# A change to a kernel

A Trainium2 kernel in raw Bass. Each change is traced through the code before it is run; then its result is given, and at the end why.

## The inputs

From the reference program:

~~~python
D_MODEL = 2048
BATCH = 1
SEQ = 256
DEPTH = 2
DEC_BATCH = 8
DEC_SEQ = 8
PAST_LEN = 2048
PAGE_SIZE = 128
HEAD_DIM = 64
A_DIM = D_MODEL // 4
B_DIM = D_MODEL // 4
C_DIM = D_MODEL // 2
A_HEADS = A_DIM // HEAD_DIM
B_HEADS = B_DIM // HEAD_DIM
C_Q_HEADS = C_DIM // HEAD_DIM
C_KV_HEADS = 2
C_GROUP = C_Q_HEADS // C_KV_HEADS
MIX_DIM = A_DIM + B_DIM + C_DIM
C_KV_DIM = C_KV_HEADS * HEAD_DIM
A_BRANCHES = ((128, 1), (512, 4), (2048, 16))
A_MAX_WINDOW = 2048
C_WINDOW = 128
BLOCK = 128
ROPE_THETA = 500000.0
ROPE_DIM = HEAD_DIM // 4
B_DECAY_LORA = 96
B_AAA_LORA = 96
B_GATE_LORA = 64
B_COLS = 3 * B_DIM + B_DECAY_LORA + B_AAA_LORA + B_GATE_LORA
IN_COLS = 3 * A_DIM + B_COLS + C_DIM + 2 * C_KV_DIM
IN_SPLITS = (A_DIM, 2 * A_DIM, 3 * A_DIM, 3 * A_DIM + B_COLS, 3 * A_DIM + B_COLS + C_DIM, 3 * A_DIM + B_COLS + C_DIM + C_KV_DIM)
B_SPLITS = (B_DIM, 2 * B_DIM, 3 * B_DIM, 3 * B_DIM + B_DECAY_LORA, 3 * B_DIM + B_DECAY_LORA + B_AAA_LORA)
~~~

The reference program's inputs, by name, type and shape:

~~~text
x_prompt: float32 [1, 256, 2048]
x_sample: float32 [8, 8, 2048]
cache_a_k: float32 [2, 8, 2048, 8, 64]
cache_a_v: float32 [2, 8, 2048, 8, 64]
cache_c_k: float32 [2, 8, 128, 2, 64]
cache_c_v: float32 [2, 8, 128, 2, 64]
state_b_wkv: float32 [2, 8, 8, 64, 64]
state_b_shift: float32 [2, 8, 1792]
g_mix: float32 [2, 2048]
w_in: float32 [2, 2048, 4608]
w_out: float32 [2, 2048, 2048]
b_mu: float32 [2, 1792]
b_w0: float32 [2, 512]
b_w2: float32 [2, 96, 512]
b_a0: float32 [2, 512]
b_a2: float32 [2, 96, 512]
b_g2: float32 [2, 64, 512]
b_k_k: float32 [2, 512]
b_k_a: float32 [2, 512]
b_r_k: float32 [2, 512]
b_lnx_w: float32 [2, 512]
b_lnx_b: float32 [2, 512]
c_sink: float32 [2, 2, 8]
g_ffn: float32 [2, 2048]
w_gate: float32 [2, 2048, 5632]
w_up: float32 [2, 2048, 5632]
w_down: float32 [2, 5632, 2048]
g_final: float32 [2048]
~~~

## The kernel

This version passes the check below. Parts that the changes do not touch are left out, as marked.

~~~python
import math
from contextlib import ExitStack
import numpy as np
import concourse.bass as bass
from concourse import mybir
ALU = mybir.AluOpType
ACT = mybir.ActivationFunctionType
AX_X = mybir.AxisListType.X
F32 = mybir.dt.float32
F32R = mybir.dt.float32r
P = 128
D = 2048
DEPTH = 2
SEQ = 256
NB = 8
TS = 8
NS = NB * TS
TOK = SEQ + NS
KT = D // P
HD = 64
DFF = 5632
FC = 11
NCH = DFF // P // FC
PAST = 2048
B_COLS = 1792
LORA_W, LORA_A, LORA_G = 96, 96, 64
SCALE = HD ** -0.5
NEG = -1.0e30
DECAY = -math.exp(-0.5)
GN_EPS = 64e-5
QA, KA, VA, BR, QC, KC, VC = 0, 4, 8, 12, 26, 34, 35
NP_TILES = 36
G_MIX, G_FFN, MU, W0, A0, KK, KA_, RK_, LNW, LNB, G_FIN, N_PAR = 0, 16, 32, 46, 50, 54, 58, 62, 66, 70, 74, 90
LEVELS = (2, 4, 8, 16, 32)
FFN = [("gu", 0)] + [x for c in range(1, NCH) for x in (("gu", c), ("down", c - 1))] + [("down", NCH - 1)]
def constants():
    parts, at = [], {}
    def put(name, a):
        a = np.asarray(a, np.float64).reshape(a.shape[0], -1)
        full = np.zeros((P, a.shape[1]))
        full[:a.shape[0]] = a
        at[name] = (sum(x.shape[1] for x in parts), a.shape[1])
        parts.append(full)
# ... lines 44 to 55 left out
    pos = np.concatenate([np.arange(SEQ), np.tile(PAST + np.arange(TS), NB)]).astype(np.float32)
# ... lines 57 to 64 left out
    def branches(dist):
        n = ((dist >= 0) & (dist <= 128)) * 1 + ((dist >= 0) & (dist <= 512) & (dist % 4 == 0)) * 1
        n = n + ((dist >= 0) & (dist <= 2048) & (dist % 16 == 0)) * 1
        return np.where(n > 0, np.log(np.maximum(n, 1)), NEG)
    def window(dist):
        return np.where((dist >= 0) & (dist <= 128), 0.0, NEG)
# ... lines 71 to 79 left out
    def own_of(seq, f):
        return np.where(seq == key[None, :] // TS, f(dist), NEG)
# ... lines 82 to 87 left out
    def pair(size):
        return ((s // (2 * size) == c // (2 * size)) & (s // size % 2 == 0) & (c // size % 2 == 1)) * 1.0
# ... lines 90 to 101 left out
    def __init__(self):
        self.n = {}
    def __call__(self, sem, by=1):
        self.n[id(sem)] = self.n.get(id(sem), 0) + by
        return self.n[id(sem)]
def segments():
    out, n = [], 0
    for l in range(DEPTH):
        for kind, c, blocks, kt, nd in (
            [("in", 0, 26, KT, 1), ("inq", 0, 8, KT, 2), ("inkv", 0, 2, KT, 1), ("out", 0, 16, KT, 3)]
            + [(kind, c, 2 * FC, KT, 1) if kind == "gu" else (kind, c, 16, FC, 1) for kind, c in FFN]
        ):
            out.append((l, kind, c, n, blocks, kt, nd))
            n += blocks
    return out
def build(nc, I, O, at):
    ctx = ExitStack()
    with ctx:
        base = [1152]
        def region(size):
            o = base[0]
            base[0] += size
            return o
        def place(name, shape, offset, dt=F32):
            return nc.alloc_sbuf_tensor_at(name, shape, dt, offset=offset)
        ncon = max(o + n for o, n in at.values())
        RX, RC, RP, RH, RW = region(20480), region(-(-ncon // 8) * 32), region(46080), region(40960), region(49152)
        RS, RM, RK = region(30720), region(1472), region(10240)
# ... lines 130 to 138 left out
        hh = place("hh", [P, KT, TOK], RH, F32R)
# ... lines 140 to 142 left out
        wh = [place(f"wh{i}", [P, KT, P], RW + 16384 + 8192 * i, F32R) for i in range(2)]
        wl = [place(f"wl{i}", [P, KT, P], RW + 32768 + 8192 * i, F32R) for i in range(2)]
# ... lines 145 to 170 left out
        kts_ = [kt_, place("kt1", [P, 512], RH + 15360)]
        S0P = place("S0P", [P, 4, P], RW + 40960)
        uu, tnv, nvs = (place(n, [P, 512], RW + 43008 + 2048 * i) for i, n in enumerate(("uu", "tnv", "nvs")))
        eA, eB, eR = (place(n, [P, 4, 2, P], RP + 20480 + 4096 * i) for i, n in enumerate(("eA", "eB", "eR")))
        mkb = [place(f"mk{i}", [P, NB * (P + TS) + HD], RP + 20480 + 4608 * i) for i in range(2)]
        mk = [m[:, 0:NB * P].rearrange("p (b c) -> p b c", b=NB) for m in mkb]
        mkd = [[m[:, j * HD:j * HD + NB * (P + TS)].rearrange("p (b c) -> p b c", b=NB) for j in range(2)] for m in mkb]
        pc = place("pc", [P, 4, 12], RP + 20480 + 12288)
        MT, WT, TT, ET, ZZ, NTm, RBm = (place(n, [P, 1024], RS + 4096 * i) for i, n in enumerate(
            ("MT", "WT", "TT", "ET", "ZZ", "NTm", "RBm")))
        tat = place("tat", [P, 512], RS + 28672)
        lora = [place(f"lora{i}", [P, 512], RS + 2048 * i) for i in range(4)]
        S0in = place("S0in", [P, NB, 4, P], RS + 8192)
        ux, vx = ([place(f"{n}{j}", [NS, 2, NB, HD], RS + (12288, 0)[j] + 4096 * i) for j in range(2)] for i, n in enumerate(("ux", "vx")))
        Sout = place("Sout", [P, NB, 4, HD], RP + 20480)
        SoutP = place("SoutP", [P, 4, HD], RP + 28672)
        stmp = place("stmp", [P, 512], RS + 20480)
        shr = place("shr", [126, P], RS + 30208)
        cK = [place(f"cK{i}", [P, 10, 512], RH if i == 0 else RW) for i in range(2)]
        cV = [place(f"cV{i}", [P, 10, 512], (RH if i == 0 else RW) + 20480) for i in range(2)]
        ktr = [place(f"ktr{i}", [P, 512], RW + 40960 + 2048 * i if i < 3 else RK + 2048 * (i - 3)) for i in range(8)]
        omC = place("omC", [P, 2, P], RW + 47104)
        q0 = RP + 20480
        qdA = [place(f"qdA{i}", [P, 4, 2, 64], q0 + 2048 * i) for i in range(2)]
        qdC = [place(f"qdC{i}", [P, 2, 2, 8, TS], q0 + 4096 + 1024 * i) for i in range(2)]
        ckc = [place(f"ckc{i}", [P, P], q0 + 6144 + 512 * i) for i in range(2)]
        cvc = [place(f"cvc{i}", [P, P], q0 + 7168 + 512 * i) for i in range(2)]
        ptC = place("ptC", [P, 2, 2, P], q0 + 8192)
        om = place("om", [P, 256], q0 + 10240)
        tk = [place(f"tk{i}", [P, 3, n], RS + o) for i, (n, o) in enumerate(((512, 0), (512, 6144), (256, 12288)))]
        ptA = place("ptA", [P, 11, P], RS)
        smA = [place(f"smA{i}", [P, 1344], RS + 15360 + 5376 * i) for i in range(2)]
# ... lines 203 to 205 left out
        qp = [place(f"qp{i}", [P, SEQ], RS + 23040 + 1024 * i) for i in range(4)]
        rt = place("rt", [P, 2, TOK], RH + 38400)
        nm = [place(f"nm{i}", [P, 2], RS + 29184 + 64 * i) for i in range(3)]
        sums = [place(f"sums{i}", [P, 2], RS + 29376 + 64 * i) for i in range(3)]
# ... lines 210 to 214 left out
        PS = ctx.enter_context(nc.psum_tensor("PS", [P, 8, 512], F32))
        def C(name, rows=P, cols=None):
            o, n = at[name]
            return con[0:rows, o:o + (cols or n)]
# ... lines 219 to 226 left out
        sem = {n: ctx.enter_context(nc.semaphore("s_" + n)) for n in names}
        segs = segments()
        block = ctx.enter_context(nc.Block())
        landed, count = {}, 0
        for (l, kind, c, n0, blocks, kts, nd) in segs:
            landed[n0] = count
            count += 16 * nd * (blocks // 2)
        def start_of(l, kind, c=0):
            return next(x[3] for x in segs if x[:3] == (l, kind, c))
        def seg(l, kind, c=0):
            return next(x for x in segs if x[:3] == (l, kind, c))
        layer_first = [start_of(l, "in") for l in range(DEPTH)]
        TURNS, GROUPS = 26, 7
        def group_of(g):
            return g // TURNS * GROUPS + min(g % TURNS // 4, GROUPS - 1)
        ROTATED = [slice(t, min(t + 2, end)) for t0, end in ((QA, VA), (QC, VC)) for t in range(t0, end, 2)]
        QUADS = ((0, 4), (4, 4), (8, 2))
        @block.sync
        def _(sp):
            want = Tally()
            outs = Tally()
            def load(j, l, kind, c, b):
                r = raw[j]
                inc = sem[f"w{j}"]
                if kind in ("in", "inkv"):
                    w = I["w_in"][l].rearrange("(k p) n -> p k n", p=P)
                    c0 = 0 if kind == "in" else KC * P
# ... lines 254 to 268 left out
            def load_gu(j, l, c, i):
                w = I["w_gate" if j == 0 else "w_up"][l].rearrange("(k p) n -> p k n", p=P)
                sp.dma_start(raw[j][:], w[:, :, bass.ds(i * P + c * FC * P, P)]).then_inc(sem[f"w{j}"], 16)
            def stream(l, kind, c=0):
                _, _, _, n0, blocks, kts, nd = seg(l, kind, c)
                def pair(i, first):
                    for j in range(2):
                        if not (first and n0 == 0):
                            sp.wait_ge(sem["wl"], 2 * i + (n0 + j - 1))
                        load_gu(j, l, c, i) if kind == "gu" else load(j, l, kind, c, 2 * i + j)
                pair(0, True)
                if blocks > 2:
                    with sp.Fori(1, blocks // 2) as i:
                        pair(i, False)
# ... lines 283 to 287 left out
            for l in range(DEPTH):
# ... lines 289 to 311 left out
                sp.dma_start(O["new_shift_sample"][l].rearrange("b (r c) -> (b r) c", c=P), shr[14:126, :]).then_inc(sem["out"], 16)
                sp.wait_ge(sem["Soc"], 9 * l + 9)
                for h2 in range(2):
                    for b in range(NB):
                        sp.dma_start(O["new_wkv_sample"][l, b].rearrange("(f h) i j -> h i f j", h=2)[h2],
                                     Sout[h2 * HD:(h2 + 1) * HD, b]).then_inc(sem["souts"], 16)
                    sp.dma_start(O["new_wkv_prompt"][l, 0].rearrange("(f h) i j -> h i f j", h=2)[h2],
                                 SoutP[h2 * HD:(h2 + 1) * HD]).then_inc(sem["souts"], 16)
                def cache(b, which, quad):
                    s = sem[f"c{which}{quad}"]
                    dst, small = (cK, ckc) if which == "K" else (cV, cvc)
                    rows = I["cache_a_" + which.lower()][l, b].rearrange("r h d -> r (h d)")
                    old = rows[0:1536].rearrange("(j g r) c -> j g r c", j=3, r=16)
                    new = rows[1536:2048].rearrange("(p r) c -> p r c", p=P)
                    for j in range(2 * quad, min(2 * quad + 2, 5)):
                        to = dst[b % 2][:, 2 * j:2 * j + 2, :]
                        if j < 3:
                            src = old[j, :, 0:8, :].rearrange("g (r i) c -> g r (i c)", i=2)
                            sp.dma_start(to.rearrange("p i c -> p (i c)"), src).then_inc(s, 16)
                        else:
                            sp.dma_start(to, new[:, 2 * j - 6:2 * j - 4, :]).then_inc(s, 16)
                    if quad == (2 if which == "K" else 0):
                        sp.dma_start(small[b % 2][:], I["cache_c_" + which.lower()][l, b].rearrange("r h d -> r (h d)")).then_inc(s, 16)
                sp.wait_ge(sem["rw"], l + 1)
                sp.wait_ge(sem["souts"], 16 * 18 * (l + 1))
                for which in "KV":
                    for quad in range(3):
                        cache(0, which, quad)
                        cache(1, which, quad)
                sp.wait_ge(sem["kvc"], 9 * (l + 1))
                sp.dma_start(snk[:], I["c_sink"][l].rearrange("k g -> (k g)").unsqueeze(1).unsqueeze(2).broadcast_to([16, TS, 1])).then_inc(sem["snk"], 16)
# ... lines 343 to 349 left out
                                  ("new_c_k_sample", tk[2][0:NS, 2, 0:P]), ("new_c_v_sample", tk[2][0:NS, 2, P:2 * P])):
                    sp.dma_start(O[name][l].rearrange("b t h d -> (b t) (h d)"), src).then_inc(sem["out"], 16)
                def next_keys(q):
                    for quad in range(3):
                        sp.wait_ge(sem["ktp"], TURNS * (4 * l + q - 1) + (8 * (quad + 1) if quad < 2 else TURNS))
                        cache(2 * q, "K", quad)
                        cache(2 * q + 1, "K", quad)
                def next_values(q):
                    for quad in range(3):
                        sp.wait_ge(sem["pvq"], 3 * (4 * l + q - 1) + quad + 1)
                        cache(2 * q, "V", quad)
                        cache(2 * q + 1, "V", quad)
                next_keys(1)
                next_keys(2)
                next_values(1)
                next_keys(3)
                next_values(2)
                next_values(3)
                sp.wait_ge(sem["out"], 16 * 12 * (l + 1))
                sp.wait_ge(sem["ktp"], TURNS * 4 * (l + 1))
                stream(l, "out")
                for kind, c in FFN:
                    stream(l, kind, c)
            for q in range(3):
                sp.wait_ge(sem["finc"], (5, 6, 6)[q])
                sp.wait_ge(sem["fina"], (5, 5, 6)[q])
                if q < 2:
                    sp.dma_start(O["y_prompt"][0, q * P:(q + 1) * P, :], yout[q][:]).then_inc(sem["fin"], 16)
                else:
# ... lines 379 to 383 left out
        def _(pool):
            def low_parts(n):
                for g in (1, 2):
                    pool.wait_ge(sem["hh"], 4 * (4 * (n // 2) + n % 2 * 3) + g + 1)
                    x = slice(4 * g, 4 * g + 4)
                    pool.tensor_tensor(hl[:, x], ht[g][:], hh[:, x].bitcast(F32), ALU.subtract).then_inc(sem["hlp"], 1)
            for l in range(DEPTH):
                if l:
# ... lines 392 to 395 left out
                low_parts(2 * l)
                pool.wait_ge(sem["xl"], l + 1)
                pool.memset(keep[:], 1.0).then_inc(sem["pool"], 1)
                pool.wait_ge(sem["pool"], 3 * l + 1)
# ... lines 400 to 404 left out
                pool.wait_ge(sem["pool"], 3 * l + 2)
                pool.tensor_tensor(xv, xv, pT[:, BR + 8:BR + 12], ALU.add).then_inc(sem["xs"], 1)
                pool.wait_ge(sem["cl"], l + 1)
                pool.tensor_tensor(dA[:], cl[:], lw[:], ALU.subtract).then_inc(sem["clr"], 1)
# ... lines 409 to 465 left out
                for q in range(NB // 2):
# ... lines 467 to 476 left out
                    a.then_inc(sem["qbd"], 1)
                pool.wait_ge(sem["hh"], 16 * l + 8)
                pool.wait_ge(sem["pvq"], 12 * (l + 1))
                for g, t0 in ((2, QC), (3, QC + 4)):
                    pool.tensor_tensor(hl[:, 4 * g:4 * g + 4, 0:SEQ], pT[:, t0:t0 + 4, 0:SEQ], hh[:, 4 * g:4 * g + 4, 0:SEQ].bitcast(F32), ALU.subtract).then_inc(sem["hpp"], 1)
                low_parts(2 * l + 1)
        @block.scalar
        def _(act):
            want = Tally()
            def take(name, by=1):
                act.wait_ge(sem[name], want(sem[name], by))
            def split(n0, i, j, kts, nd):
                act.wait_ge(sem[f"w{j}"], 16 * nd * i + (landed[n0] + 16 * nd))
                if not (n0 == 0 and isinstance(i, int) and i == 0):
                    act.wait_ge(sem["mm"], 2 * i + (n0 + j - 1))
                act.activation(wh[j][:, 0:kts], raw[j][:, 0:kts], ACT.Copy).then_inc(sem["wh"], 1)
            def stream(l, kind, c=0, ready=False, ahead=None):
                _, _, _, n0, blocks, kts, nd = seg(l, kind, c)
                if not ready:
                    split(n0, 0, 0, kts, nd)
                def pair(i, last):
                    split(n0, i, 1, kts, nd)
                    if kind == "gu":
                        act.wait_ge(sem["mm"], 2 * i + (n0 + 1))
                        act.activation(ge[:], PS[:, 0, 0:TOK], ACT.Exp, scale=-1.0).then_inc(sem["gexp"], 1)
                    if not last:
                        split(n0, i + 1, 0, kts, nd)
                    elif ahead:
                        _, _, _, m0, _, k2, d2 = seg(*ahead)
                        split(m0, 0, 0, k2, d2)
                if blocks > 2:
                    with act.Fori(0, blocks // 2 - 1) as i:
                        pair(i, False)
                pair(blocks // 2 - 1, True)
            def squares():
                for g in range(4):
                    act.activation(sq[:, 4 * g:4 * g + 4], xT[:, 4 * g:4 * g + 4], ACT.Square).then_inc(sem["sq"], 1)
            def root(x):
                take("vr")
                act.activation(x[:], x[:], ACT.Sqrt).then_inc(sem["sd"], 1)
            def hi_parts():
                root(rsb)
                for g in range(4):
                    take("ht")
                    act.activation(hh[:, 4 * g:4 * g + 4], ht[g % 3][:], ACT.Copy).then_inc(sem["hh"], 1)
            for q in range(12):
                take("xtr")
# ... lines 524 to 528 left out
            for l in range(DEPTH):
# ... lines 530 to 635 left out
                def key_tiles(q):
                    for t in range(TURNS):
                        if q == 1 and t in (4, 8):
                            exps(0, t == 4)
                        g = TURNS * (4 * l + q) + t
                        n = QUADS[t // 8][1] * P if t < 24 else P
                        take("ktp")
                        if g >= 8:
                            act.wait_ge(sem["sc"], group_of(g - 8) + 1)
                        act.activation(ktr[g % 8][:, 0:n], PS[:, 4 + g % 2, 0:n], ACT.Copy).then_inc(sem["ktc"], 1)
                def exps(q, first=None):
                    i = q % 2
                    if first in (None, True):
                        take("bnm")
                        act.activation(smA[i][:], smA[i][:], ACT.Exp, bias=snm[i][:, 0:1], accum_out=ssu[i][:, 0:1])
                    if first in (None, False):
                        for b2 in range(2):
                            act.activation(smC[i][:, b2], smC[i][:, b2], ACT.Exp, bias=snm[i][:, 1 + b2:2 + b2], accum_out=ssu[i][:, 1 + b2:2 + b2])
                        act.activation(ssk[i][:], snm[i][:, 1:3], ACT.Exp, bias=snk[:, 0:1]).then_inc(sem["bex"], 1)
                act.wait_ge(sem["snk"], 16 * (l + 1))
                key_tiles(0)
                for q in range(NB // 2):
# ... lines 658 to 661 left out
                    for r in range(4):
# ... lines 663 to 667 left out
                            act.activation(ptA[:, 8:10], bank[:, 0:2], ACT.Copy)
                            a = act.activation(ptA[0:NS, 10], bank[0:NS, 2], ACT.Copy)
                        else:
                            bank = PS[:, 7, :].rearrange("p (b k c) -> p b k c", b=2, k=2)
                            act.activation(ptC[:, :, 0], bank[:, :, 0], ACT.Copy)
                            a = act.activation(ptC[0:NS, :, 1], bank[0:NS, :, 1], ACT.Copy)
                        a.then_inc(sem["ptd"], 1)
                    if q < NB // 2 - 1:
                        exps(q + 1)
                act.wait_ge(sem["ktp"], TURNS * 4 * (l + 1))
                for g, t0 in enumerate((QA, BR, QC, QC + 4)):
                    act.activation(hh[:, 4 * g:4 * g + 4, 0:SEQ], pT[:, t0:t0 + 4, 0:SEQ], ACT.Copy).then_inc(sem["hh"], 1)
                act.wait_ge(sem["pvq"], 12 * (l + 1))
                _, _, _, n0, _, kts, nd = seg(l, "out")
                split(n0, 0, 0, kts, nd)
                act.wait_ge(sem["bo"], 4 * (l + 1))
                for g, t0 in enumerate((QA, BR, QC, QC + 4)):
                    act.activation(hh[:, 4 * g:4 * g + 4, SEQ:TOK], pT[:, t0:t0 + 4, SEQ:TOK], ACT.Copy).then_inc(sem["hh"], 1)
                stream(l, "out", ready=True, ahead=(l, *FFN[0]))
                hi_parts()
                for i, (kind, c) in enumerate(FFN):
                    stream(l, kind, c, ready=True, ahead=(l, *FFN[i + 1]) if i + 1 < len(FFN) else None)
            root(rsb)
            for q in range(1, 12, 2):
# ... lines 692 to 696 left out
        def _(dve):
            want = Tally()
            def take(name, by=1):
                dve.wait_ge(sem[name], want(sem[name], by))
            def done(ins, name="dve"):
                ins.then_inc(sem[name], 1)
                dve.wait_ge(sem[name], want(sem[name]))
            tt, ts, stt = dve.tensor_tensor, dve.tensor_scalar, dve.scalar_tensor_tensor
            def split(n, j, kts):
                dve.wait_ge(sem["wh"], n + 1)
                tt(wl[j][:, 0:kts], raw[j][:, 0:kts], wh[j][:, 0:kts].bitcast(F32), ALU.subtract).then_inc(sem["wl"], 1)
            def stream(l, kind, c=0, ready=False, ahead=None):
                _, _, _, n0, blocks, kts, nd = seg(l, kind, c)
                tile0 = {"in": 0, "inq": QC, "inkv": KC}.get(kind, 0)
                if not ready:
                    split(n0, 0, kts)
                if kind == "out":
                    dve.wait_ge(sem["hpp"], 2 * (l + 1))
                if kind == "out" or (kind, c) == FFN[-1]:
                    done(dve.memset(ssum[:], 0.0))
                def drain(i, j):
                    if kind in ("in", "inq", "inkv"):
                        dve.wait_ge(sem["mm"], 2 * i + (n0 + j + 1))
                        dve.tensor_copy(pT[:, bass.ds(2 * i + (tile0 + j), 1), :].rearrange("p o t -> p (o t)"), PS[:, j, 0:TOK]).then_inc(sem["ev"], 1)
                    elif kind in ("out", "down"):
                        dve.wait_ge(sem["mm"], 2 * i + (n0 + j + 1))
                        x = xT[:, bass.ds(2 * i + j, 1), :].rearrange("p o t -> p (o t)")
                        tt(x, x, PS[:, j, 0:TOK], ALU.add).then_inc(sem["ev"], 1)
                        if kind == "out" or c == NCH - 1:
                            m = 2 * KT * l + (KT if kind == "down" else 0)
                            dve.wait_ge(sem["ev"], 2 * i + (n0 + j + 1))
                            tt(ga[:], x, x, ALU.mult).then_inc(sem["sqd"], 1)
                            dve.wait_ge(sem["sqd"], 2 * i + (m + j + 1))
                            tt(ssum[:], ssum[:], ga[:], ALU.add).then_inc(sem["ssd"], 1)
                            dve.wait_ge(sem["ssd"], 2 * i + (m + j + 1))
                    elif j == 0:
                        pairs = (l * NCH + c) * FC
                        dve.wait_ge(sem["gexp"], i + (pairs + 1))
                        ts(gt[:], ge[:], 1.0, None, ALU.add).then_inc(sem["act"], 1)
                        dve.wait_ge(sem["act"], 5 * (i + pairs) + 1)
                        dve.reciprocal(gt[:], gt[:]).then_inc(sem["act"], 1)
                        dve.wait_ge(sem["act"], 5 * (i + pairs) + 2)
                        tt(gt[:], gt[:], PS[:, 0, 0:TOK], ALU.mult).then_inc(sem["ev"], 1)
                    else:
                        pairs = (l * NCH + c) * FC
                        dve.wait_ge(sem["mm"], 2 * i + (n0 + 2))
                        dve.wait_ge(sem["ev"], 2 * i + (n0 + 1))
                        hi = ah[c % 2][:, bass.ds(i, 1), :].rearrange("p o t -> p (o t)")
                        lo = al[c % 2][:, bass.ds(i, 1), :].rearrange("p o t -> p (o t)")
                        tt(hi, gt[:], PS[:, 1, 0:TOK], ALU.mult).then_inc(sem["act"], 1)
                        tt(ga[:], gt[:], PS[:, 1, 0:TOK], ALU.mult).then_inc(sem["ev"], 1)
                        dve.wait_ge(sem["act"], 5 * (i + pairs) + 3)
                        dve.wait_ge(sem["ev"], 2 * i + (n0 + 2))
                        tt(lo, ga[:], hi.bitcast(F32), ALU.subtract).then_inc(sem["act"], 2)
                def pair(i, last):
                    split(2 * i + (n0 + 1), 1, kts)
                    drain(i, 0)
                    if not last:
                        split(2 * i + (n0 + 2), 0, kts)
                    elif ahead:
                        _, _, _, m0, _, k2, _ = seg(*ahead)
                        split(m0, 0, k2)
                    drain(i, 1)
                if blocks > 2:
                    with dve.Fori(0, blocks // 2 - 1) as i:
                        pair(i, False)
                pair(blocks // 2 - 1, True)
                dve.wait_ge(sem["ev"], n0 + blocks)
            def rms(first=False):
                if first:
                    for g in range(4):
                        take("sq")
                        x = sq[:, 4 * g:4 * g + 4].rearrange("p k t -> p t k")
                        done(dve.tensor_reduce(ht[0][:, g], x, AX_X, ALU.add), "ssum")
                take("nmm")
                done(ts(rsb[:], PS[:, 2, 0:TOK], 1.0 / D, 1e-6, ALU.mult, ALU.add), "vr")
                take("sd")
                done(dve.reciprocal(rsb[:], rsb[:]))
            def norm(g0, n):
                rms(n == 0)
                def scaled(g):
                    for k in range(4):
                        a = stt(ht[g % 3][:, k], xT[:, 4 * g + k], par[:, g0 + 4 * g + k:g0 + 4 * g + k + 1], rsb[:], ALU.mult, ALU.mult)
                    done(a, "ht")
                def low(g, by):
                    take("hh", by)
                    done(tt(hl[:, 4 * g:4 * g + 4], ht[g % 3][:], hh[:, 4 * g:4 * g + 4].bitcast(F32), ALU.subtract), "hl")
# ... lines 784 to 789 left out
            def banks(b, nt):
                return PS[0:nt, b:b + 2, 0:4 * nt].rearrange("p b (h t) -> p b h t", h=4)
            def heads(x, nt):
                return x[0:nt, 0:8 * nt].rearrange("p (b h t) -> p b h t", b=2, h=4)
            def mask(name, nt):
                return C(name, nt, nt).unsqueeze(1).unsqueeze(1).broadcast_to([nt, 2, 4, nt])
            def halves():
                return [slice(0, HD), slice(HD, P)]
            zs = [0]
            def rotated(u):
                n = ROTATED[u].stop - ROTATED[u].start
                x, y = pT[:, ROTATED[u]], rt[:, 0:n]
                wide = lambda name: C(name).unsqueeze(1).broadcast_to([P, n, TOK])
                take("rot")
                tt(y, PS[:, 2:2 + n, 0:TOK] if u % 2 == 0 else PS[:, 5:5 + n, 0:TOK], wide("sin"), ALU.mult).then_inc(sem["rotc"], 1)
                done(tt(x, x, wide("cos"), ALU.mult))
                take("rotc")
                done(tt(x, x, y, ALU.add), "rope")
# ... lines 808 to 810 left out
                def difference(k0, k1):
                    x, p = xm[:, k0:k1], pB[:, k0:k1]
                    done(tt(x[:, :, 1:TOK], p[:, :, 0:TOK - 1], p[:, :, 1:TOK], ALU.subtract))
                    ts(x[:, :, 0:1], p[:, :, 0:1], -1.0, None, ALU.mult)
                    return tt(sam(x)[:, :, :, 0], shf[:, :, k0:k1].rearrange("p b k -> p k b"), sam(p)[:, :, :, 0], ALU.subtract)
# ... lines 816 to 885 left out
                    def corner(size, hf):
                        m = C(f"lev{size}", nt, nt).unsqueeze(1).broadcast_to([nt, 4, nt])
                        done(tt(quad(ET, hf), quad(MT, hf), m, ALU.mult), "et")
# ... lines 889 to 936 left out
                def expand(f):
                    for h2 in range(2):
                        cols = slice((2 * f + h2) * HD, (2 * f + h2 + 1) * HD)
                        a = tt(ux[f % 2][:, h2], uu[0:NS, cols].unsqueeze(1).broadcast_to([NS, NB, HD]), own, ALU.mult)
                    done(a, "ux")
# ... lines 942 to 966 left out
            def attention(l):
# ... lines 968 to 1001 left out
                def weighted(q):
                    i = q % 2
                    take("bex")
                    done(tt(ssu[i][:, 1:3], ssu[i][:, 1:3], ssk[i][:], ALU.add))
                    done(dve.reciprocal(ssu[i][:], ssu[i][:]))
                    take("pvq", 3)
                    v3 = lambda z: z.rearrange("p (h d) -> p h d", h=4)
                    stt(v3(om[:]), v3(PS[:, 6, 0:256]), ssu[i][:, 0:1], C("headof").unsqueeze(2).broadcast_to([P, 4, HD]), ALU.mult, ALU.mult)
                    for b2 in range(2):
                        a = stt(omC[:, b2], PS[:, 7, b2 * P:(b2 + 1) * P], ssu[i][:, 1 + b2:2 + b2], C("headones"), ALU.mult, ALU.mult)
                    done(a, "om")
                def outputs(q):
                    take("sel")
                    o = SEQ + 2 * TS * q
                    for hf in range(2):
                        dve.tensor_copy(pT[:, QA + 2 * hf:QA + 2 * hf + 2, o:o + 2 * TS],
                                        PS[:, 7, 256:320].rearrange("p (f h t) -> p h f t", f=2, h=2)[:, hf])
                    for b2 in range(2):
                        a = dve.tensor_copy(pT[:, QC:QC + 8, o + b2 * TS:o + b2 * TS + TS],
                                            PS[:, 7, 320 + 64 * b2:384 + 64 * b2].rearrange("p (i t) -> p i t", i=8))
                    done(a, "bo")
                scores(0)
                for q in range(NB // 2):
                    if q:
                        outputs(q - 1)
                    if q < NB // 2 - 1:
                        scores(q + 1)
                    weighted(q)
                dve.wait_ge(sem["oc"], 24 * (l + 1))
                take("hh", 4)
                for g, t0 in enumerate((QA, BR)):
                    tt(hl[:, 4 * g:4 * g + 4, 0:SEQ], pT[:, t0:t0 + 4, 0:SEQ], hh[:, 4 * g:4 * g + 4, 0:SEQ].bitcast(F32), ALU.subtract)
                outputs(NB // 2 - 1)
                split(start_of(l, "out"), 0, KT)
                for g, t0 in enumerate((QA, BR, QC, QC + 4)):
                    take("hh")
                    done(tt(hl[:, 4 * g:4 * g + 4, SEQ:TOK], pT[:, t0:t0 + 4, SEQ:TOK], hh[:, 4 * g:4 * g + 4, SEQ:TOK].bitcast(F32), ALU.subtract), "mix")
            dve.wait_ge(sem["con2"], 16)
            for l in range(DEPTH):
                take("part")
                dve.tensor_copy(par[:], PS[:, 6, 0:N_PAR])
                done(dve.tensor_copy(shf[:].rearrange("p b k -> p (b k)"), PS[:, 7, 0:NB * 14]))
                ts(npar[:], par[:, W0:W0 + 8], 0.5, None, ALU.mult)
                ts(kap[:, 0:4], par[:, KA_:KA_ + 4], 0.5, None, ALU.mult)
# ... lines 1046 to 1049 left out
                stream(l, "in", ahead=(l, "inq"))
                stream(l, "inq", ready=True, ahead=(l, "inkv"))
                stream(l, "inkv", ready=True)
                rwkv(l)
                attention(l)
# ... lines 1055 to 1069 left out
        def _(pe):
            want = Tally()
            def take(name, by=1):
                pe.wait_ge(sem[name], want(sem[name], by))
            rots = [0]
            mm = lambda out, lhsT, rhs, start=True, stop=True: pe.matmul(out, lhsT, rhs, start=start, stop=stop, skip_group_check=True)
            tr = lambda out, x: pe.transpose(out, x, con[0:x.shape[0], at["ident"][0]:at["ident"][0] + x.shape[0]])
            def stream(l, kind, c=0, inputs=0):
                _, _, _, n0, blocks, kts, nd = seg(l, kind, c)
                xh, xl = (ah[c % 2], al[c % 2]) if kind == "down" else (hh, hl)
                def pair(i, first):
                    for j in range(2):
                        pe.wait_ge(sem["wl"], 2 * i + (n0 + j + 1))
                        if not (first and n0 == 0):
                            pe.wait_ge(sem["ev"], 2 * i + (n0 + j - 1))
                        for k in range(kts):
                            if first and j == 0 and k % 4 == 0 and kind in ("in", "gu") and c == 0:
                                g = k // 4
                                pe.wait_ge(sem["hl" if g in (0, 3) else "hlp"], inputs + (1, 1, 2, 2)[g])
                            mm(PS[:, j, 0:TOK], wh[j][:, k], xh[:, k], k == 0, False)
                            mm(PS[:, j, 0:TOK], wh[j][:, k], xl[:, k], False, False)
                            a = mm(PS[:, j, 0:TOK], wl[j][:, k], xh[:, k], False, k == kts - 1)
                        a.then_inc(sem["mm"], 1)
                pair(0, True)
                if blocks > 2:
                    with pe.Fori(1, blocks // 2) as i:
                        pair(i, False)
            def token_sums(n):
                if n == 0:
                    pe.wait_ge(sem["con2"], 16)
                    for g in range(4):
                        take("ssum")
                        a = mm(PS[:, 2, 0:TOK], C("ones"), ht[0][:, g], g == 0, g == 3)
                else:
                    pe.wait_ge(sem["ssd"], KT * n)
                    a = mm(PS[:, 2, 0:TOK], C("ones"), ssum[:])
                a.then_inc(sem["nmm"], 1)
            def bank2(b, h, nt):
                return PS[0:nt, b + h // 4, (h % 4) * nt:(h % 4 + 1) * nt]
            def head(x, h, nt):
                return x[0:nt, h * nt:(h + 1) * nt]
            def rotate(u):
                if u % 9 >= 2:
                    pe.wait_ge(sem["rotc"], rots[0] - 1)
                for i, tile in enumerate(range(ROTATED[u].start, ROTATED[u].stop)):
                    a = mm(PS[:, (2, 5)[u % 2] + i, 0:TOK], C("rot"), pT[:, tile])
                a.then_inc(sem["rot"], 1)
                rots[0] += 1
            def rwkv(l):
                def few_sums(x, b, name):
                    for f in range(4):
                        a = mm(PS[32 * f:32 * f + 32, b, 0:TOK], C("headones")[:, HD - 16:HD + 16], x[:, f])
                    a.then_inc(sem[name], 1)
                def spread(x, b0, name):
                    for f in range(4):
                        r = slice(32 * f, 32 * f + 32)
                        a = mm(PS[:, b0 + f, 0:TOK], C("spread")[r], x[r])
                    a.then_inc(sem[name], 1)
                def head_sums(x, b0, name):
                    for f in range(4):
                        a = mm(PS[:, b0 + f, 0:TOK], C("headones"), x[:, f])
                    a.then_inc(sem[name], 1)
# ... lines 1132 to 1176 left out
                    def gram(b, x, y):
                        for f in range(4):
                            a = mm(PS[0:nt, b + f // 2, (f % 2) * 2 * nt:(f % 2 + 1) * 2 * nt], x[:, f, cols],
                                   y[:, f, :, 0:nt])
                        a.then_inc(sem["G"], 1)
# ... lines 1182 to 1292 left out
            def attention(l):
# ... lines 1294 to 1304 left out
                for u in range(24 + 3):
# ... lines 1306 to 1321 left out
                    if u >= 3:
# ... lines 1323 to 1326 left out
                        if v >= 2:
                            pe.wait_ge(sem["oc"], 24 * l + v - 1)
                        mm(PS[r, 4 + v % 2, 0:SEQ], vals[:, 0, :], ppt[v % 2][:, 0:SEQ], True, False)
                        mm(PS[r, 4 + v % 2, P:SEQ], vals[:, 1, :], ppt[v % 2][:, SEQ:384], False, True).then_inc(sem["O"], 1)
                pe.wait_ge(sem["oc"], 24 * (l + 1))
                def turn(q, t):
                    g = TURNS * (4 * l + q) + t
                    bank = PS[:, 4 + g % 2, :]
                    if t < 24:
                        quad, j = t // 8, t % 4
                        b2, f = j // 2, j % 2 * 2 + t // 4 % 2
                        if t % 8 == 0:
                            pe.wait_ge(sem[f"cK{quad}"], 64 * (4 * l + q + 1))
                    if t >= 2 or q:
                        pe.wait_ge(sem["ktc"], g - 1)
                    if t < 24:
                        k0, n = QUADS[quad]
                        for k in range(n):
                            a = tr(bank[:, k * P:(k + 1) * P], cK[b2][:, k0 + k, f * P:(f + 1) * P])
                    else:
                        a = tr(bank[:, 0:P], ckc[t - 24][:])
                    a.then_inc(sem["ktp"], 1)
                def score(q, group):
                    g0 = TURNS * (4 * l + q) + 4 * group
                    if group < 6:
                        quad, fi = group // 2, group % 2
                        n = QUADS[quad][1] * P
                        pe.wait_ge(sem["ktc"], g0 + 4)
                        for j in range(4):
                            b2, fh = j // 2, j % 2
                            a = mm(PS[32 * j:32 * j + 32, quad, 0:n], qdA[q % 2][:, 2 * fh + fi, b2, 32 * fh:32 * fh + 32],
                                   ktr[(g0 + j) % 8][:, 0:n], fi == 0, fi == 1)
# ... lines 1359 to 1380 left out
                def values(q):
                    pe.wait_ge(sem["bex"], 4 * l + q + 1)
                    x, y = smA[q % 2], smC[q % 2]
                    for r in range(4):
# ... lines 1385 to 1393 left out
                        else:
                            for b2 in range(2):
                                tr(bank[:, 2 * b2], y[:, b2, 0:P])
                                a = tr(bank[0:NS, 2 * b2 + 1], y[:, b2, P:192])
                        a.then_inc(sem["pt2"], 1)
                    pe.wait_ge(sem["ptd"], 4 * (4 * l + q) + 4)
                    for j in range(4):
                        mm(PS[32 * j:32 * j + 32, 6, 0:256], ptA[0:NS, 10, 32 * j:32 * j + 32],
                           tk[1][0:NS, 2, j % 2 * 256:j % 2 * 256 + 256], True, False)
                    for b2 in range(2):
                        mm(PS[:, 7, b2 * P:(b2 + 1) * P], ptC[0:NS, b2, 1], tk[2][0:NS, 2, P:2 * P], b2 == 0, False)
                    pe.wait_ge(sem["cV0"], 96 * (4 * l + q + 1))
                    for b2 in range(2):
                        mm(PS[:, 7, b2 * P:(b2 + 1) * P], ptC[:, b2, 0], cvc[b2][:], False, True)
                    for k in range(10):
                        if k in (4, 8):
                            pe.wait_ge(sem[f"cV{k // 4}"], 32 * (3 - k // 4) * (4 * l + q + 1))
                        for j in range(4):
                            a = mm(PS[32 * j:32 * j + 32, 6, 0:256], ptA[:, k, 32 * j:32 * j + 32],
                                   cV[j // 2][:, k, j % 2 * 256:j % 2 * 256 + 256], False, k == 9)
                        if k in (3, 7, 9):
                            a.then_inc(sem["pvq"], 1)
                def select(q):
                    take("om")
                    for f in range(2):
                        mm(PS[:, 7, 256 + 32 * f:288 + 32 * f], om[:, f * P:(f + 1) * P], C("selA"))
                    for b2 in range(2):
                        a = mm(PS[:, 7, 320 + 64 * b2:384 + 64 * b2], omC[:, b2], C("selC"))
                    a.then_inc(sem["sel"], 1)
                keys(0)
# ... lines 1424 to 1441 left out
            for l in range(DEPTH):
                pe.wait_ge(sem["par"], 16 * 13 * (l + 1))
                tr(PS[:, 6, 0:N_PAR], prow[:])
                tr(PS[:, 7, 0:NB * 14], srow[:]).then_inc(sem["part"], 1)
                token_sums(2 * l)
                stream(l, "in", inputs=4 * l)
                stream(l, "inq")
                stream(l, "inkv")
                pe.wait_ge(sem["ev"], start_of(l, "out"))
                rwkv(l)
                attention(l)
                pe.wait_ge(sem["mix"], 4 * l + 4)
                pe.wait_ge(sem["hpp"], 2 * (l + 1))
                stream(l, "out")
                token_sums(2 * l + 1)
                for i, (kind, c) in enumerate(FFN):
                    if kind == "down":
                        pe.wait_ge(sem["act"], 5 * FC * (l * NCH + c + 1))
                    stream(l, kind, c, inputs=0 if i else 4 * l + 2)
            token_sums(2 * DEPTH)
            for q in range(12):
                g, tau = divmod(q, 3)
# ... lines 1464 to 1470 left out
_OUTS = [
# ... lines 1472 to 1479 left out
def kernel(**inputs):
# ... lines 1481 to 1485 left out
    handles = {"con": nc.dram_tensor("in_con", con.shape, F32, kind="ExternalInput").ap()}
    for name, a in inputs.items():
        a = np.ascontiguousarray(a)
        arrays[f"in_{name}"] = a
        handles[name] = nc.dram_tensor(f"in_{name}", a.shape, mybir.dt.from_np(a.dtype), kind="ExternalInput").ap()
    outs = {n: nc.dram_tensor(f"out_{n}", s, F32, kind="ExternalOutput").ap() for n, s in _OUTS}
# ... lines 1492 to 1495 left out
~~~

## The check

Each version is built for the chip and then run in the instruction-level simulator with its race detector on. The run must end, and the outputs must be finite and agree with the reference within bounds. A version can fail by a data race, a semaphore race, a deadlock, NaN or inf, wrong values, a read of memory that it has not written, or a refusal by the build. The simulator fills memory that was never written with NaN and refuses most reads of bytes that still belong to an earlier tile.

## Change 1, to the kernel above

~~~diff
--- before.py
+++ after.py
@@ -186,8 +186,8 @@
         SoutP = place("SoutP", [P, 4, HD], RP + 28672)
         stmp = place("stmp", [P, 512], RS + 20480)
         shr = place("shr", [126, P], RS + 30208)
-        cK = [place(f"cK{i}", [P, 10, 512], RH if i == 0 else RW) for i in range(2)]
-        cV = [place(f"cV{i}", [P, 10, 512], (RH if i == 0 else RW) + 20480) for i in range(2)]
+        cV = [place(f"cV{i}", [P, 10, 512], RH if i == 0 else RW) for i in range(2)]
+        cK = [place(f"cK{i}", [P, 10, 512], (RH if i == 0 else RW) + 20480) for i in range(2)]
         ktr = [place(f"ktr{i}", [P, 512], RW + 40960 + 2048 * i if i < 3 else RK + 2048 * (i - 3)) for i in range(8)]
         omC = place("omC", [P, 2, P], RW + 47104)
         q0 = RP + 20480
@@ -241,6 +241,11 @@
             return g // TURNS * GROUPS + min(g % TURNS // 4, GROUPS - 1)
         ROTATED = [slice(t, min(t + 2, end)) for t0, end in ((QA, VA), (QC, VC)) for t in range(t0, end, 2)]
         QUADS = ((0, 4), (4, 4), (8, 2))
+        LASTQ = NB // 2 - 1
+        def values_in(l, q, quad):
+            if q == LASTQ:
+                return sem[f"cK{quad}"], 64 * (5 * l + 5)
+            return sem[f"cV{quad}"], 32 * (3 - quad) * (LASTQ * l + q + 1)
         @block.sync
         def _(sp):
             want = Tally()
@@ -318,8 +323,9 @@
                     sp.dma_start(O["new_wkv_prompt"][l, 0].rearrange("(f h) i j -> h i f j", h=2)[h2],
                                  SoutP[h2 * HD:(h2 + 1) * HD]).then_inc(sem["souts"], 16)
                 def cache(b, which, quad):
-                    s = sem[f"c{which}{quad}"]
-                    dst, small = (cK, ckc) if which == "K" else (cV, cvc)
+                    last = which == "V" and b // 2 == LASTQ
+                    s = sem[f"c{'K' if last else which}{quad}"]
+                    dst, small = (cK, ckc) if which == "K" or last else (cV, cvc)
                     rows = I["cache_a_" + which.lower()][l, b].rearrange("r h d -> r (h d)")
                     old = rows[0:1536].rearrange("(j g r) c -> j g r c", j=3, r=16)
                     new = rows[1536:2048].rearrange("(p r) c -> p r c", p=P)
@@ -330,7 +336,7 @@
                             sp.dma_start(to.rearrange("p i c -> p (i c)"), src).then_inc(s, 16)
                         else:
                             sp.dma_start(to, new[:, 2 * j - 6:2 * j - 4, :]).then_inc(s, 16)
-                    if quad == (2 if which == "K" else 0):
+                    if quad == (2 if which == "K" or last else 0):
                         sp.dma_start(small[b % 2][:], I["cache_c_" + which.lower()][l, b].rearrange("r h d -> r (h d)")).then_inc(s, 16)
                 sp.wait_ge(sem["rw"], l + 1)
                 sp.wait_ge(sem["souts"], 16 * 18 * (l + 1))
@@ -356,7 +362,10 @@
                         cache(2 * q + 1, "K", quad)
                 def next_values(q):
                     for quad in range(3):
-                        sp.wait_ge(sem["pvq"], 3 * (4 * l + q - 1) + quad + 1)
+                        if q < LASTQ:
+                            sp.wait_ge(sem["pvq"], 3 * (4 * l + q - 1) + quad + 1)
+                        else:
+                            sp.wait_ge(sem["ktp"], TURNS * (4 * l + q) + (8 * (quad + 1) if quad < 2 else TURNS))
                         cache(2 * q, "V", quad)
                         cache(2 * q + 1, "V", quad)
                 next_keys(1)
@@ -366,7 +375,7 @@
                 next_values(2)
                 next_values(3)
                 sp.wait_ge(sem["out"], 16 * 12 * (l + 1))
-                sp.wait_ge(sem["ktp"], TURNS * 4 * (l + 1))
+                sp.wait_ge(sem["pvq"], 12 * l + 9)
                 stream(l, "out")
                 for kind, c in FFN:
                     stream(l, kind, c)
@@ -674,7 +683,7 @@
                         a.then_inc(sem["ptd"], 1)
                     if q < NB // 2 - 1:
                         exps(q + 1)
-                act.wait_ge(sem["ktp"], TURNS * 4 * (l + 1))
+                act.wait_ge(sem["pvq"], 12 * l + 9)
                 for g, t0 in enumerate((QA, BR, QC, QC + 4)):
                     act.activation(hh[:, 4 * g:4 * g + 4, 0:SEQ], pT[:, t0:t0 + 4, 0:SEQ], ACT.Copy).then_inc(sem["hh"], 1)
                 act.wait_ge(sem["pvq"], 12 * (l + 1))
@@ -1029,10 +1038,12 @@
                     weighted(q)
                 dve.wait_ge(sem["oc"], 24 * (l + 1))
                 take("hh", 4)
-                for g, t0 in enumerate((QA, BR)):
+                def low_prompt(g, t0):
                     tt(hl[:, 4 * g:4 * g + 4, 0:SEQ], pT[:, t0:t0 + 4, 0:SEQ], hh[:, 4 * g:4 * g + 4, 0:SEQ].bitcast(F32), ALU.subtract)
+                low_prompt(0, QA)
                 outputs(NB // 2 - 1)
                 split(start_of(l, "out"), 0, KT)
+                low_prompt(1, BR)
                 for g, t0 in enumerate((QA, BR, QC, QC + 4)):
                     take("hh")
                     done(tt(hl[:, 4 * g:4 * g + 4, SEQ:TOK], pT[:, t0:t0 + 4, SEQ:TOK], hh[:, 4 * g:4 * g + 4, SEQ:TOK].bitcast(F32), ALU.subtract), "mix")
@@ -1082,6 +1093,18 @@
                         pe.wait_ge(sem["wl"], 2 * i + (n0 + j + 1))
                         if not (first and n0 == 0):
                             pe.wait_ge(sem["ev"], 2 * i + (n0 + j - 1))
+                        if first and j == 0 and kind == "out":
+                            pe.wait_ge(sem["hh"], 16 * l + 12)
+                            for k in range(kts):
+                                mm(PS[:, j, 0:TOK], wh[j][:, k], xh[:, k], k == 0, False)
+                            for k in range(kts):
+                                mm(PS[:, j, 0:TOK], wl[j][:, k], xh[:, k], False, False)
+                            pe.wait_ge(sem["mix"], 4 * l + 4)
+                            pe.wait_ge(sem["hpp"], 2 * (l + 1))
+                            for k in range(kts):
+                                a = mm(PS[:, j, 0:TOK], wh[j][:, k], xl[:, k], False, k == kts - 1)
+                            a.then_inc(sem["mm"], 1)
+                            continue
                         for k in range(kts):
                             if first and j == 0 and k % 4 == 0 and kind in ("in", "gu") and c == 0:
                                 g = k // 4
@@ -1336,7 +1359,7 @@
                         quad, j = t // 8, t % 4
                         b2, f = j // 2, j % 2 * 2 + t // 4 % 2
                         if t % 8 == 0:
-                            pe.wait_ge(sem[f"cK{quad}"], 64 * (4 * l + q + 1))
+                            pe.wait_ge(sem[f"cK{quad}"], 64 * (5 * l + q + 1))
                     if t >= 2 or q:
                         pe.wait_ge(sem["ktc"], g - 1)
                     if t < 24:
@@ -1402,15 +1425,17 @@
                            tk[1][0:NS, 2, j % 2 * 256:j % 2 * 256 + 256], True, False)
                     for b2 in range(2):
                         mm(PS[:, 7, b2 * P:(b2 + 1) * P], ptC[0:NS, b2, 1], tk[2][0:NS, 2, P:2 * P], b2 == 0, False)
-                    pe.wait_ge(sem["cV0"], 96 * (4 * l + q + 1))
+                    old, small = (cV, cvc) if q < LASTQ else (cK, ckc)
+                    for quad in (0,) if q < LASTQ else (0, 2):
+                        pe.wait_ge(*values_in(l, q, quad))
                     for b2 in range(2):
-                        mm(PS[:, 7, b2 * P:(b2 + 1) * P], ptC[:, b2, 0], cvc[b2][:], False, True)
+                        mm(PS[:, 7, b2 * P:(b2 + 1) * P], ptC[:, b2, 0], small[b2][:], False, True)
                     for k in range(10):
                         if k in (4, 8):
-                            pe.wait_ge(sem[f"cV{k // 4}"], 32 * (3 - k // 4) * (4 * l + q + 1))
+                            pe.wait_ge(*values_in(l, q, k // 4))
                         for j in range(4):
                             a = mm(PS[32 * j:32 * j + 32, 6, 0:256], ptA[:, k, 32 * j:32 * j + 32],
-                                   cV[j // 2][:, k, j % 2 * 256:j % 2 * 256 + 256], False, k == 9)
+                                   old[j // 2][:, k, j % 2 * 256:j % 2 * 256 + 256], False, k == 9)
                         if k in (3, 7, 9):
                             a.then_inc(sem["pvq"], 1)
                 def select(q):
@@ -1450,8 +1475,6 @@
                 pe.wait_ge(sem["ev"], start_of(l, "out"))
                 rwkv(l)
                 attention(l)
-                pe.wait_ge(sem["mix"], 4 * l + 4)
-                pe.wait_ge(sem["hpp"], 2 * (l + 1))
                 stream(l, "out")
                 token_sums(2 * l + 1)
                 for i, (kind, c) in enumerate(FFN):
~~~

### Trace

1. The hunks in order.
   - cV and cK swap places: cV0 at RH, cV1 at RW, cK0 at RH+20480, cK1 at RW+20480.
   - LASTQ = 3 and `values_in` are added (semaphores cK0..2, cV0..2).
   - `cache` sends V of b = 6, 7 into cK and ckc, counted on the cK semaphores.
   - The small load of that case moves to quad 2.
   - `next_values(3)` waits on ktp instead of pvq.
   - SP, before `stream(l, "out")`, and ACT, before the prompt `hh` copies, wait for pvq 12l+9 instead of ktp.
   - DVE: the BR `low_prompt` moves behind `outputs(3)` and `split`.
   - PE: the first block of "out" is reordered in bank 0, with waits on hh, mix and hpp inside.
   - PE: the key wait counts 5 batches a layer; `values` picks its buffers by q; the mix and hpp waits before the stream go.

2. Bytes. `cK`/`cV` are 10·512·4 = 20480 each. `hh` is 16·320·4 = 20480 at RH, so it coincides with cV0. cK0 fills RH+20480..40960. cV1 fills RW+0..20480, and `wh[0]` begins at RW+16384 and runs to 24576, crossing from cV1 into cK1. `wh[1]` is 24576..32768 and `wl[0]` 32768..40960, both in cK1. `wl[1]`, `ktr` 0 to 2 and `omC` lie above 40960. The declarations of raw and `hl` are left out; RW+0..16384 and RH+20480 are the places left by the printed offsets. No size grows.

3. Does the swap expose `rt` (RH+38400) or `kt1` (RH+15360) to a new DMA? The initial loads of both K and V follow the same waits, `rw` l+1 and `souts`, with nothing between them. The union of bytes written after those waits is unchanged, so exchanging the names inside it adds no early write.

4. Counts on cK. An ordinary batch adds, for quads 0 and 1, 2 sequences · 2 transfers · 16 = 64. Quad 2 adds 2·(16+16) = 64. The V batch for q = 3 has `last` true, and its small load comes with quad 2, so it too adds 64 on each. A layer adds 320. Keys wait for 64(5l+q+1): l=0,q=0 gives 64; l=0,q=3 gives 256; l=1,q=0 gives 384. The last values wait for 64(5l+5) = 320, then 640. All agree.

5. Counts on cV. Three batches a layer remain, with 96, 64 and 32 per batch. `32 * (3 - quad) * (LASTQ * l + q + 1)` gives 96 at l=0,q=0; 288 at l=0,q=2; 384 at l=1,q=0. These match, and q = 3 never asks for cV.

6. Can V increments on cK satisfy the key wait of q = 3? SP issues V quad 0 after ktp 26(4l+3)+8, which follows PE's wait on cK0 and all eight turns of quad 0. Quad 1 needs +16, behind the wait at t = 8; quad 2 needs all 26, behind the wait at t = 16 and both `ckc` transposes. Each wait sees only its own batch, and every wait asks for the full total, as the Trainium skill's DMA page requires. Layer 1's first key batch is behind `rw` 2, long after `values(3)` of layer 0.

7. Are the overwritten cK bytes finished with? V quad 0 writes k 0..3 of both buffers, and turns 0..7 read just those. Quad 1 writes 4..7 after turns 8..15. Quad 2 writes 8..9 and `ckc` after turn 25. The ktp increment sits on the last transpose of a turn, and the Trainium skill's TensorE page has matmuls completing in program order. No write overtakes a read.

8. `values(3)`: waits on cK0 and cK2 come before `small[b2]` = `ckc`; `ckc` is counted in quad 2, hence the `(0, 2)` tuple. k = 4 waits for cK1, k = 8 for cK2 again. Shapes equal those of cV and cvc. For q < 3, cvc arrives with quad 0 and that wait stands. Every operand has its writer behind a wait.

9. Is pvq 12l+9 enough for the early writers? It is reached at k = 9 of `values(2)`, the last reader of cV. ACT then writes `hh`, exactly cV0, while V for q = 3 goes to cK0: disjoint. SP loads raw in RW+0..16384, inside cV1, also free. ACT's source, pT prompt columns, is final because PE passed `oc` 24(l+1) before any of these pvq increments. ACT's `split` of `wh[0]`, which touches cK1, still follows pvq 12(l+1).

10. `hl` lies over cK0, read until pvq 12l+12. Pool waits for that explicitly. DVE reaches it through `take("pvq", 3)` in `weighted(3)`, before `low_prompt(0, QA)`. `wl[0]` is written by DVE after that as well. `wl[1]` over `omC` is written after `outputs(3)` took sel.

11. Moved `low_prompt(1, BR)`: it now may overlap ACT's sample copies into `hh`. It reads columns 0..255, they write 256..319; no shared element. Pool's groups 2 and 3 already ran beside those ACT writes. Its result has no increment of its own, but four `mix` increments follow it on DVE, a strict FIFO by the skill, and its destination columns differ from theirs. PE reads `hl` only after mix 4l+4.

12. PE block 0 of "out". wl n0+1 and hh 16l+12 are awaited. The hh count per layer is 4 (first norm), 8 (prompt), 12 (sample), 16 (second norm), so 12 means every column is written. Then 16 products with `wh`, 16 with `wl`, both on `xh`; then mix and hpp; then 16 on `xl`. Only the very first has start, the last has stop and mm. The same 48 products accumulate in bank 0, so the sum differs at most in rounding. The block 1 products follow behind the same waits.

13. Is bank 0 still read when PE starts earlier? wl n0+1 comes from DVE's `split` after `outputs(3)`, so DVE's score work is done; ACT's ptA and ptC copies precede its `split`. No reader remains.

14. Cycles. DVE waits hh 16l+8, which needs pvq 12l+9; then sel, given by PE after `om`; then wh, which ACT gives before waiting for `bo`; DVE gives `bo` before it waits for wh. PE then waits for hh 12 and mix, both free of PE's stream. SP's `next_values(3)` needs only turns of q = 3, whose keys were issued earlier in SP's order. Exact PE placement of `keys(3)` is in left-out lines of `attention`, but it must precede `values(3)`, and `values(2)` needs nothing issued later. No cycle appears.

15. Weighing: no fault was found in counts, overlap, PSUM or order. The riskiest new access is the V load for q = 3 into cK, closed by `TURNS * (4 * l + q) + (8 * (quad + 1) if quad < 2 else TURNS)`; next is the early `hh` write over cV0, closed by pvq 12l+9. The left-out lines of `attention` and `keys` leave a small remainder. The forecast is a pass.

Verdict before the run: it passes the check (chance of passing: 90 in 100).

### Result

The version passed the check. It also gave the right result on a Trainium2 chip.

## Why change 1 passed

A near version failed with a semaphore race:

~~~text
SemaphoreRace: PE (I-10497) waits for semaphore $109 s_cV0 >= 288, which can be met by SP (I-438) (incremented it to 208), SP (I-439) (incremented it to 224), SP (I-440) (incremented it to 240), SP (I-441) (incremented it to 256), SP (I-442) (incremented it to 272), SP (I-443) (incremented it to 288) and also by SP (I-442) (incremented it to 272), SP (I-443) (incremented it to 288), SP (I-453) (incremented it to 304), SP (I-454) (incremented it to 320), SP (I-455) (incremented it to 336), SP (I-456) (incremented it to 352): on hardware the wait may pass after either.
~~~

From that version to this one:

~~~diff
--- before.py
+++ after.py
@@ -244,7 +244,7 @@
         LASTQ = NB // 2 - 1
         def values_in(l, q, quad):
-            per = (32 + 64 * LASTQ + 32 * (LASTQ + 1), 64 * (LASTQ + 1), 32 * (LASTQ + 2))[quad]
-            each = (96, 64, 32)[quad]
-            return per * l + (each * (q + 1) if q < LASTQ else per)
+            if q == LASTQ:
+                return sem[f"cK{quad}"], 64 * (5 * l + 5)
+            return sem[f"cV{quad}"], 32 * (3 - quad) * (LASTQ * l + q + 1)
         @block.sync
         def _(sp):
@@ -324,6 +324,6 @@
                                  SoutP[h2 * HD:(h2 + 1) * HD]).then_inc(sem["souts"], 16)
                 def cache(b, which, quad):
-                    s = sem[f"c{which}{quad}"]
                     last = which == "V" and b // 2 == LASTQ
+                    s = sem[f"c{'K' if last else which}{quad}"]
                     dst, small = (cK, ckc) if which == "K" or last else (cV, cvc)
                     rows = I["cache_a_" + which.lower()][l, b].rearrange("r h d -> r (h d)")
@@ -1360,5 +1360,5 @@
                         b2, f = j // 2, j % 2 * 2 + t // 4 % 2
                         if t % 8 == 0:
-                            pe.wait_ge(sem[f"cK{quad}"], 64 * (4 * l + q + 1))
+                            pe.wait_ge(sem[f"cK{quad}"], 64 * (5 * l + q + 1))
                     if t >= 2 or q:
                         pe.wait_ge(sem["ktc"], g - 1)
@@ -1428,10 +1428,10 @@
                     old, small = (cV, cvc) if q < LASTQ else (cK, ckc)
                     for quad in (0,) if q < LASTQ else (0, 2):
-                        pe.wait_ge(sem[f"cV{quad}"], values_in(l, q, quad))
+                        pe.wait_ge(*values_in(l, q, quad))
                     for b2 in range(2):
                         mm(PS[:, 7, b2 * P:(b2 + 1) * P], ptC[:, b2, 0], small[b2][:], False, True)
                     for k in range(10):
                         if k in (4, 8):
-                            pe.wait_ge(sem[f"cV{k // 4}"], values_in(l, q, k // 4))
+                            pe.wait_ge(*values_in(l, q, k // 4))
                         for j in range(4):
                             a = mm(PS[32 * j:32 * j + 32, 6, 0:256], ptA[:, k, 32 * j:32 * j + 32],
~~~

The easy break is counting the last value batch. `next_values(3)` now waits for `ktp`, not for a `pvq` of `values(2)`, so its loads can be in flight before PE's q = 2 value wait is met.

The near version counted them on the cV semaphores, quad 0 on `cV0`. In layer 0 its wait for q = 2 was 96·3 = 288. I-438 to I-443 are six transfers, 192 to 288, likely quad 0 of q = 2. I-453 to I-456 are four more, 304 to 352, likely quad 0 of q = 3, whose small load moved to quad 2. The message lets those four stand in for I-438 to I-441. The DMA skill page gives the same rule: with two DMAs on one semaphore in flight, a later one's increments can fill the count.

Here `s = sem[f"c{'K' if last else which}{quad}"]` counts the batch on cK. The q = 3 load waits for `TURNS * (4 * l + q) + (8 * (quad + 1) if quad < 2 else TURNS)`, which PE reaches only after passing that quad's key wait, so every earlier cK wait is met. The cV batches that remain each follow the previous batch's `pvq`, after PE's wait. The totals follow: `64 * (5 * l + q + 1)` for keys, 64·5 = 320 for the last values in layer 0.

The trace in hindsight. The forecast was right. Step 6 decided it: it asks whether the value increments can satisfy another cK wait and closes that with the `ktp` waits; step 4 recounts 64 per batch and 320 per layer. Step 5 checks only the cV totals, not that the cV batches are ordered, and no step names what sharing cV would have done.



Steps 2, 9 and 10 place `raw` and `hl` by guess, since their declarations are left out. Step 14 rests on the unseen placement of `keys(3)`, and step 6 on the unseen increments of `rw`. The pass settles the doubt about a cycle and about the early `hh` and `raw` writes for the schedules run, in the simulator and in the chip run.

To carry over. When a load is released by a different event so that it can run ahead of its predecessor, check that, for every earlier wait on the semaphore it increments, either the wait has been passed or the increments it counts have all been made before the load is issued, as well as the final totals.
